# A change to a kernel

A Trainium2 kernel in Tile for eight cores. Each change is traced through the code before it is run; then its result is given, and at the end why.

## The inputs

From the reference program:

~~~python
D_MODEL = 1024
BATCH = 1
SEQ = 512
DEPTH = 2
N_MIXERS = 2
N_HGRN_LAYERS = (DEPTH + 1) // 2
N_HYENA_LAYERS = DEPTH // 2
HG_EXPAND = 128
HG_HEADS = D_MODEL // HG_EXPAND
HG_DK = HG_EXPAND
HG_DV = D_MODEL // HG_HEADS
HG_CHUNK = 64
HY_SHORT_CONV = 3
HY_FILTER_WIDTH = 64
HY_FILTER_INNER = 2
HY_EMB_DIM = 33
HY_BANDS = (HY_EMB_DIM - 1) // 2
HY_MAX_DECAY = math.log(1e-2) / 0.3
HY_MIN_DECAY = math.log(1e-2) / 1.5
D_FF = 4 * D_MODEL
NORM_EPS = 1e-6
kernel_name = "hybrid_hgrn2_hyena_adaln_encoder"
_drawn_inputs = setup_float32
def setup_float32(seed: int = 0) -> dict:
    key = jax.random.key(0)
    ks = jax.random.split(key, 24)
    D, NA, NB, W = D_MODEL, N_HGRN_LAYERS, N_HYENA_LAYERS, HY_FILTER_WIDTH
    nrm = lambda k, s: jax.random.normal(k, s, jnp.float32)
    return {
        "x": nrm(ks[0], (BATCH, SEQ, D)),
        "c": nrm(ks[1], (BATCH, D)),
        "ada_w": nrm(ks[2], (DEPTH, 2, D, 3 * D)) * (0.5 * D ** -0.5),
        "ada_b": nrm(ks[3], (DEPTH, 2, 3 * D)) * 0.02,
        "norm_g": 1.0 + 0.02 * nrm(ks[4], (DEPTH, 2, D)),
        "hg_w_in": nrm(ks[5], (NA, D, 5 * D)) * D ** -0.5,
        "hg_lower_bounds": nrm(ks[6], (2, NA, D)) * 0.1,
        "hg_norm_g": 1.0 + 0.02 * nrm(ks[7], (NA, HG_DV)),
        "hg_w_out": nrm(ks[8], (NA, D, D)) * D ** -0.5,
        "hy_w_in": nrm(ks[9], (NB, D, 3 * D)) * D ** -0.5,
        "hy_b_in": nrm(ks[10], (NB, 3 * D)) * 0.02,
        "hy_conv_w": nrm(ks[11], (NB, HY_SHORT_CONV, 3 * D)) * HY_SHORT_CONV ** -0.5,
        "hy_conv_b": nrm(ks[12], (NB, 3 * D)) * 0.02,
        "hy_filt_w_in": nrm(ks[13], (NB, HY_EMB_DIM, W)) * HY_EMB_DIM ** -0.5,
        "hy_filt_w_mid": nrm(ks[14], (NB, HY_FILTER_INNER, W, W)) * W ** -0.5,
        "hy_filt_b": nrm(ks[15], (NB, HY_FILTER_INNER + 1, W)) * 0.1,
        "hy_filt_freq": 1.0 + 0.1 * nrm(ks[16], (NB, W)),
        "hy_filt_w_out": nrm(ks[17], (NB, W, 2 * D)) * (0.05 * W ** -0.5),
        "hy_skip": nrm(ks[18], (NB, D)),
        "hy_w_out": nrm(ks[19], (NB, D, D)) * D ** -0.5,
        "mlp_w1": nrm(ks[20], (DEPTH, D, D_FF)) * D ** -0.5,
        "mlp_w2": nrm(ks[21], (DEPTH, D_FF, D)) * D_FF ** -0.5,
        "final_g": 1.0 + 0.02 * nrm(ks[22], (D,)),
    }
def setup_float32(seed=0):
    import zlib
    import numpy as np
    out = dict(_drawn_inputs(seed))
    spreads = {}
    factors = {'norm_g': 3.208,
     'hg_norm_g': 8.0,
     'hy_b_in': 5.838,
     'hy_conv_b': 5.377,
     'hy_filt_freq': 5.112,
     'final_g': 2.834}
    for name, (base, spread) in spreads.items():
        noise = np.random.default_rng([zlib.crc32(name.encode()), seed]).standard_normal(out[name].shape)
        drawn = base * np.exp(spread * noise) if base else spread * noise
        out[name] = __import__('jax').numpy.asarray(drawn.astype(out[name].dtype))
    for name, factor in factors.items():
        out[name] = (out[name] * factor).astype(out[name].dtype)
    return out
def setup_inputs():
    return {k: jnp.asarray(v).astype(jnp.bfloat16) for k, v in setup_float32(0).items()}
~~~

## The kernel

This version passes the check below. Parts that the changes do not touch are left out, as marked.

~~~python
import math
import ml_dtypes
import numpy as np
import concourse.bass as bass
from concourse import mybir
from concourse.libnrt import PhysicalAddress, get_dma_mask_from_physical, logical_to_physical_core_id
ALL = ("core_a", "core_b", "hbm")
G = [list(range(8))]
BF = mybir.dt.bfloat16
F32 = mybir.dt.float32
I32 = mybir.dt.int32
ACTF = mybir.ActivationFunctionType
OP = mybir.AluOpType
L = 512
EPS = 1e-6
def input_shard_spec():
    return {
        "ada_w": (None, None, None, ALL),
        "ada_b": (None, None, ALL),
        "mlp_w1": (None, None, ALL),
        "mlp_w2": (None, ALL, None),
    }
def _tables():
# ... lines 24 to 32 left out
    lay = lambda a: np.ascontiguousarray(a.reshape(4, 128, L).transpose(1, 0, 2)).astype(ml_dtypes.bfloat16)
    dft = np.stack([lay(cos), lay(sf), lay(si)], axis=1)
    t = np.linspace(0.0, 1.0, L, dtype=np.float32)
    bands = np.linspace(1e-4, 15.0, 16, dtype=np.float32)
# ... lines 37 to 48 left out
    m = np.ascontiguousarray(np.broadcast_to(m, (128, 6, 4, 32))).reshape(128, 6 * 128).astype(ml_dtypes.bfloat16)
    return dft, embT, deltas.reshape(8, 128), negt.astype(np.float32), ident, m
def kernel(tc, ins, outs):
    nc = tc.nc
    E = mybir.EngineType
    with tc.sbuf_pool(name="sb", bufs=1) as sb, tc.psum_pool(name="pp", bufs=8) as pp:
        with tc.manual_schedule(engines={E.PE, E.Activation, E.DVE, E.SP, E.Pool}):
            _body(tc, nc, ins, outs, sb, pp)
def _body(tc, nc, ins, outs, sb, pp):
    V, S, T, P = nc.vector, nc.scalar, nc.tensor, nc.gpsimd
    out = outs[0]
    dft_h, embT_h, del_h, negt_h, id_h, mask_h = _tables()
    dft_d = nc.inline_tensor(dft_h, name="t_dft")
    emb_d = nc.inline_tensor(embT_h, name="t_emb")
    del_d = nc.inline_tensor(del_h, name="t_del")
    negt_d = nc.inline_tensor(negt_h, name="t_negt")
    id_d = nc.inline_tensor(id_h, name="t_id")
    mask_d = nc.inline_tensor(mask_h, name="t_mask")
    dma = nc.sync.dma_start
    gdma = nc.gpsimd.dma_start
    tags = {}
    for t_, n_, names in (
        ("wd", 1, "win dft m1y0"),
        ("dgx", 1, "dg dgf"),
        ("wo", 1, "wo0 wo1 fin"),
# ... lines 74 to 95 left out
    def sbt(shape, dt, name):
        if name in tags:
            return sb.tile(shape, dt, name=name, tag=tags[name][0], bufs=tags[name][1])
        return sb.tile(shape, dt, name=name)
    def ps(dt=F32, name="ps"):
        return pp.tile([128, 512 if dt == F32 else 1024], dt, tag="ps", name=name)
    def ap(t, off, dims):
        b = t[:]
        return bass.AP(b.tensor, b.offset + off, [list(b.ap[0])] + [list(d) for d in dims])
    def act(o, i, f, **k):
        return S.activation(out=o, in_=i, func=f, **k)
    def after(d, inst):
        tc.add_manual_dep(d.ins, inst.ins.name, mybir.DependencyInfo(mybir.DependencyClass.Sync, mybir.DependencyReason.DATA), reason="load window")
# ... lines 109 to 118 left out
    aw = [sbt([128, 8, 384], BF, f"aw{i}") for i in range(4)]
    def load_aw(i):
        return dma(out=aw[i][:], in_=ins["ada_w"][i // 2, i % 2].rearrange("(k p) c -> p k c", p=128))
    wrm = sbt([128, 512], BF, "wrm")
    V.memset(wrm[:], 0.0)
    dma(out=xin[0][:], in_=ins["x"][0, 0:128, :])
    adma(out=xin[1][:], in_=ins["x"][0, 128:256, :])
    dma(out=xin[2][:], in_=ins["x"][0, 256:384, :])
    S.preload_act_table_set("silu_and_others")
    dma(out=crow[:], in_=ins["c"][0].rearrange("(k p) -> k p", p=128))
    dma(out=xin[3][:], in_=ins["x"][0, 384:512, :])
    dma(out=ident[:], in_=id_d[:])
    gdma(out=embT[:], in_=emb_d[:])
    gdma(out=fwin[:], in_=ins["hy_filt_w_in"][0])
    dma(out=frow[0:3, :], in_=ins["hy_filt_b"][0])
    dma(out=frow[3:4, :], in_=ins["hy_filt_freq"][:])
    dma(out=vrow[0:12, :], in_=ins["ada_b"][:].rearrange("a b (q p) -> (a b q) p", p=128))
    load_aw(0)
    dma(out=vrow[12:44, :], in_=ins["norm_g"][:].rearrange("a b (q p) -> (a b q) p", p=128))
    dma(out=vrow[44:45, :], in_=ins["hg_norm_g"][:])
    gdma(out=fwmid[:], in_=ins["hy_filt_w_mid"][0].rearrange("m a b -> a m b"))
    pid = nc.sync.partition_id()
    win = sbt([128, 5, 8, 128], BF, "win")
    def load_win(s):
        return dma(out=win[:, s, :, :], in_=ins["hg_w_in"][0].rearrange("(k p) (s h c) -> p k s h c", p=128, s=5, h=8)[:, :, s, bass.ds(pid, 1), :].rearrange("p k o c -> p k (o c)"))
    load_win(0)
    load_win(2)
# ... lines 146 to 155 left out
    def load_wo(i, deps=(), gs=range(4)):
        src = ins["hg_w_out" if i == 0 else "hy_w_out"][0].rearrange("(k p) c -> p k c", p=128)
        for g in gs:
            d = dma(out=wo[i][:, 2 * g:2 * g + 2, :], in_=src[:, 2 * g:2 * g + 2, :])
            for x_ in deps:
                after(d, x_)
    def load_w1(i, deps=()):
        s1 = ins["mlp_w1"][i].rearrange("(k p) c -> p k c", p=128)
        for g in range(2):
            d = dma(out=w1[i][:, 4 * g:4 * g + 4, :], in_=s1[:, 4 * g:4 * g + 4, :])
            for x_ in deps:
                after(d, x_)
    def load_w2(i, deps=()):
        s2 = ins["mlp_w2"][i].rearrange("(k p) c -> p k c", p=128)
        for g in range(2):
            d = dma(out=w2[i][:, 2 * g:2 * g + 2, :], in_=s2[:, 2 * g:2 * g + 2, :])
            for x_ in deps:
                after(d, x_)
    dft = sbt([128, 3, 4, 512], BF, "dft")
    def later_loads(gate):
        after(load_win(3), gate)
        load_win(1)
        load_aw(1)
        dma(out=maskt[:], in_=mask_d[:])
        load_win(4)
        load_aw(2)
        load_wo(0)
        dma(out=xmy[:], in_=ins["x"][0, bass.ds(pid * 64, 64), :])
        for r0, n_, src in (
            (8, 3, ins["hy_b_in"][0].rearrange("(s h c) -> s h c", s=3, h=8)),
            (11, 9, ins["hy_conv_w"][0].rearrange("j (s h c) -> (j s) h c", s=3, h=8)),
            (20, 3, ins["hy_conv_b"][0].rearrange("(s h c) -> s h c", s=3, h=8)),
        ):
            dma(out=vrowb[r0:r0 + n_, :], in_=src[:, bass.ds(pid, 1), :].rearrange("s o c -> s (o c)"))
        dma(out=vrowb[0:8, :], in_=ins["final_g"][:].rearrange("(q p) -> q p", p=128))
        dma(out=fwout[:], in_=ins["hy_filt_w_out"][0].rearrange("w (d h c) -> w d h c", d=2, h=8)[:, :, bass.ds(pid, 1), :].rearrange("w d o c -> w d (o c)"))
        dma(out=negt[:], in_=negt_d[:])
        dma(out=delb[:], in_=del_d[bass.ds(pid, 1), :].to_broadcast([128, 128]))
        dma(out=skb[:], in_=ins["hy_skip"][:].rearrange("o (h c) -> (o h) c", h=8)[bass.ds(pid, 1), :])
        load_w1(0)
    ones = sbt([128, 128], BF, "ones")
# ... lines 197 to 199 left out
    U = sbt([128, 3, 514], BF, "U")
    MAGIC = 12582912.0
# ... lines 202 to 206 left out
    def filt_mm(m, part):
        if part == 0:
            fil["p"] = ps()
        c = slice(128 * part, 128 * part + 128)
        T.matmul(fil["p"][0:64, c], lhsT=fm32[:, m - 1, :], rhs=fil["cur"][:, c], start=True, stop=True)
    def filt_mm0():
        fil["p"] = ps()
        T.matmul(fil["p"][0:64, :], lhsT=embw[:], rhs=embT[:], start=True, stop=True)
    def filt_a(m):
        p = fil["p"]
        ya = sbt([64, 512], F32, f"fya{m}")
        yb = sbt([64, 512], F32, f"fyb{m}")
        act(ya[:], p[0:64, :], ACTF.Identity, scale=fr[:], bias=fb[:, m:m + 1])
        fil["ya"], fil["yb"] = ya, yb
    def filt_r1(pool=False):
        act(fil["yb"][:], fil["ya"][:], ACTF.Identity, bias=mgc[:])
        if pool:
            return
        act(fil["yb"][:], fil["yb"][:], ACTF.Identity, bias=ngc[:])
    def filt_r2():
        ya, yb = fil["ya"], fil["yb"]
        P.tensor_tensor(out=ya[:], in0=yb[:], in1=ya[:], op=OP.subtract)
    def filt_b(m):
        hd = sbt([64, 512], F32 if m < 2 else BF, f"hd{m}")
        act(hd[:], fil["ya"][:], ACTF.Sin, scale=-6.283185)
        fil["cur"] = hd
    def allgather(dst, src):
        with tc.collective(replica_groups=G, shared_outs=[dst], sems=1) as cc:
            (recv,) = cc.sems
            inc = cc.remote_dma_broadcast_einops(dst, src, remote_sem=recv, repeat="R p f -> S p R f")
            cc.wait_inc(recv, inc, acquire=[dst])
    embw = sbt([33, 64], F32, "embw")
    P.tensor_copy(out=embw[:], in_=fwin[:])
# ... lines 240 to 245 left out
    def warm(n):
        p = ps()
        for _ in range(n):
            T.matmul(p[:], lhsT=wrm[:, 0:128], rhs=wrm[:], start=True, stop=True)
# ... lines 250 to 255 left out
    g0 = sbt([128, 8, 3], F32, "g0")
    cc0 = tc.collective(replica_groups=G, shared_outs=[g0[:]], sems=1)
    cc = cc0.__enter__()
    mhalf = sbt([128, 4], F32, "mhalf")
    P.memset(mhalf[:], -0.5)
    act(junk[:], xin[0][:], ACTF.Square, scale=sqc, accum_out=ss[:, 0:1])
    V.scalar_tensor_tensor(out=junk2[:], in0=xin[1][:], scalar=sqc * sqc, in1=xin[1][:], op0=OP.mult, op1=OP.mult, accum_out=ss[:, 1:2])
    act(junk[:], xin[2][:], ACTF.Square, scale=sqc, accum_out=ss[:, 2:3])
    act(junk[:, 0:512], xin[3][:, 0:512], ACTF.Square, scale=sqc, accum_out=ss[:, 3:4])
    V.scalar_tensor_tensor(out=junk2[:, 512:1024], in0=xin[3][:, 512:1024], scalar=sqc * sqc, in1=xin[3][:, 512:1024], op0=OP.mult, op1=OP.mult, accum_out=ss[:, 4:5])
    act(csil[:], pc_[:, 0:8], ACTF.Silu)
    rs0 = sbt([128, 4], F32, "rs0")
    P.tensor_tensor(out=ss[:, 3:4], in0=ss[:, 3:4], in1=ss[:, 4:5], op=OP.add)
    P.tensor_scalar(out=ss[:, 0:4], in0=ss[:, 0:4], scalar1=EPS, scalar2=None, op0=OP.add)
    P.tensor_tensor(out=rs0[:], in0=ss[:, 0:4], in1=mhalf[:], op=OP.pow)
    fvec = sbt([64, 4], F32, "fvec")
    V.tensor_copy(out=fvec[:], in_=pf_[0:64, 0:4])
    fr = sbt([64, 1], F32, "fr")
    V.tensor_scalar(out=fr[:], in0=fvec[:, 3:4], scalar1=1.0 / (2.0 * math.pi), scalar2=None, op0=OP.mult)
    fb = sbt([64, 3], F32, "fb")
    V.tensor_scalar(out=fb[:], in0=fvec[:, 0:3], scalar1=fr[:], scalar2=None, op0=OP.mult)
    filt_mm0()
    warm(6)
    xn = xin
    act(xn[3][:], xin[3][:], ACTF.Copy, scale=rs0[:, 3:4])
    filt_a(0)
    for t in range(3):
        V.tensor_scalar(out=xn[t][:], in0=xin[t][:], scalar1=rs0[:, t:t + 1], scalar2=None, op0=OP.mult)
    filt_r1(True)
    pt = ps(BF)
    T.transpose(pt[:, 0:45], vrow[:], ident[0:45, 0:45])
    vec = sbt([128, 45], F32, "vec")
    V.tensor_copy(out=vec[:], in_=pt[:, 0:45])
    p = ps()
    for q in range(3):
        for k in range(8):
            T.matmul(p[:, q:q + 1], lhsT=aw[0][:, k, q * 128:(q + 1) * 128], rhs=csil[:, k:k + 1], start=(k == 0), stop=(k == 7))
    m0 = sbt([128, 3], F32, "m0")
    V.tensor_tensor(out=m0[:], in0=p[:, 0:3], in1=vec[:, 0:3], op=OP.add)
    warm(2)
    inc = cc.remote_dma_broadcast_einops(g0[:], m0[:], remote_sem=cc.sems[0], repeat="R p f -> S p R f")
    cc.wait_inc(cc.sems[0], inc, acquire=[g0[:]])
    cc0.__exit__(None, None, None)
    P.tensor_scalar(out=fil["yb"][:], in0=fil["yb"][:], scalar1=ngc[0:64, :], scalar2=None, op0=OP.add)
    filt_r2()
    Amul = sbt([128, 4, 8], F32, "Amul")
    md = sbt([128, 4, 24], F32, "md")
    def finish_mod(i):
        V.scalar_tensor_tensor(out=Amul[:, i, :], in0=md[:, i, 8:16], scalar=1.0, in1=vec[:, 12 + 8 * i:20 + 8 * i], op0=OP.add, op1=OP.mult)
    hnT = [sbt([128, 2, 512], BF, f"hnT{b}") for b in range(4)]
    pts = []
    for b2 in range(4):
        pt = ps(BF)
        for j in range(2):
            o = 512 * j
            if b2 == 3 and j == 1:
                pt, o = ps(BF), 0
            for t in range(4):
                T.transpose(pt[:, o + t * 128:o + (t + 1) * 128], xn[t][:, (2 * b2 + j) * 128:(2 * b2 + j + 1) * 128], ident[:])
            pts.append(pt[:, o:o + 512])
    g_in = V.tensor_copy(out=md[:, 0, :], in_=g0[:].rearrange("p r q -> p (r q)"))
    finish_mod(0)
    later_loads(g_in)
    for b in range(8):
        b2, j = b // 2, b % 2
        if b in (2, 3, 6):
            act(hnT[b2][:, j, :], pts[b], ACTF.Identity, scale=Amul[:, 0, b:b + 1], bias=md[:, 0, b:b + 1])
        else:
            V.tensor_scalar(out=hnT[b2][:, j, :], in0=pts[b], scalar1=Amul[:, 0, b:b + 1], scalar2=md[:, 0, b:b + 1], op0=OP.mult, op1=OP.add)
    filt_b(0)
    def proj_mm(p, s):
        for k in range(8):
            T.matmul(p[:], lhsT=win[:, s, k, :], rhs=hnT[k // 2][:, k % 2, :], start=(k == 0), stop=(k == 7))
    F = sbt([128, 2, 512], F32, "F")
    Kt = sbt([128, 2, 2, 256], BF, "Kt")
    Qt = sbt([128, 2, 2, 256], BF, "Qt")
    def halves(a):
        return a.rearrange("p (h t) -> p h t", h=2)
    pq_ = ps()
    proj_mm(pq_, 0)
    q = sbt([128, 512], BF, "q")
    Kd = sbt([128, 512], BF, "Kd")
    act(q[:], pq_[:], ACTF.Silu)
    S.preload_act_table_set("sigmoid_and_others")
    for d in range(2):
        p = ps()
        proj_mm(p, 2 + d)
        act(F[:, d, :], p[:], ACTF.Sigmoid)
        act(Kt[:, :, d, :], halves(p[:]), ACTF.Sigmoid, scale=-1.0)
        V.tensor_tensor(out=Qt[:, :, 1 - d, :], in0=halves(q[:]), in1=halves(F[:, d, :]), op=OP.mult)
    V.tensor_tensor(out=halves(Kd[:]), in0=Kt[:, :, 0, :], in1=Kt[:, :, 1, :], op=OP.add)
    pv = ps()
    for t in range(4):
        for k in range(8):
            T.matmul(pv[:, t * 128:(t + 1) * 128], lhsT=hnT[k // 2][:, k % 2, t * 128:(t + 1) * 128], rhs=win[:, 1, k, :], start=(k == 0), stop=(k == 7))
    vt = sbt([128, 4, 128], BF, "vt")
    S.preload_act_table_set("silu_and_others")
    act(vt[:].rearrange("p t v -> p (t v)"), pv[:], ACTF.Copy)
    Ds = {1: (F, 512)}
    for h in (2, 4, 8, 16, 32, 64, 128):
        src, nb = Ds[h // 2]
        d2 = sbt([128, 2, nb // 2], F32, f"D{h}")
        P.tensor_tensor(out=d2[:], in0=ap(src, 0, [[nb, 2], [2, nb // 2]]), in1=ap(src, 1, [[nb, 2], [2, nb // 2]]), op=OP.mult)
        Ds[h] = (d2, nb // 2)
    EK, EQ = {}, {}
    for h in (4, 8, 16, 32, 64, 128):
        d_, nb = Ds[h]
        EK[h] = sb.tile([128, 512], BF, name=f"EK{h}", tag="EK", bufs=3)
        EQ[h] = sb.tile([128, 512], BF, name=f"EQ{h}", tag="EQ", bufs=3)
    def expand(h):
        d_, nb = Ds[h]
        vw = lambda t: t[:].rearrange("p (n e h) -> p n e h", e=2, h=h)
        act(vw(EK[h]), ap(d_, 1, [[2, nb // 2], [nb - 1, 2], [0, h]]), ACTF.Copy)
        P.tensor_copy(out=vw(EQ[h]), in_=ap(d_, nb + 1, [[2, nb // 2], [-(nb + 1), 2], [0, h]]))
    pg = ps()
    pgf = [lambda k=k: T.matmul(pg[:], lhsT=win[:, 4, k, :], rhs=hnT[k // 2][:, k % 2, :], start=(k == 0), stop=(k == 7)) for k in range(8)]
    m1 = sbt([128, 9], F32, "m1")
    pada = {1: ps()}
    def ada_fill(i, q, k):
        T.matmul(pada[min(i, 2)][:, 3 * (i - 1) + q:3 * (i - 1) + q + 1], lhsT=aw[i][:, k, q * 128:(q + 1) * 128], rhs=csil[:, k:k + 1], start=(k == 0), stop=(k == 7))
    af = {i: [lambda i=i, q_=q_, k=k: ada_fill(i, q_, k) for q_ in range(3) for k in range(8)] for i in (1, 2, 3)}
    l1 = [lambda i=i: filt_mm(1, i) for i in range(4)]
    l2 = [lambda i=i: filt_mm(2, i) for i in range(4)]
    slots = {
        (1, 0): l1[0:2],
        (1, 1): l1[2:4],
        (2, 0): pgf[0:1],
        (2, 1): pgf[1:2],
        (4, 0): pgf[2:3],
        (4, 1): pgf[3:4],
        (8, 0): pgf[4:5],
        (8, 1): pgf[5:6],
        (16, 0): l2[0:1] + af[1][:12],
        (16, 1): l2[1:2] + af[1][12:],
        (32, 0): l2[2:3],
        (32, 1): l2[3:4],
        (64, 0): pgf[6:7],
        (64, 1): pgf[7:8],
    }
    pm = [ps(), ps()]
    def active(t, h, off, n):
        return ap(t, off, [[2 * h, n // (2 * h)], [256 + h, 2], [1, h]])
    def masked(lev, h, hf):
        p, c0 = pm[lev // 3], (lev % 3) * 128
        for i in (2 * hf, 2 * hf + 1):
            for d in range(2):
                for j in range(4):
                    o = 128 * i + 32 * j
                    ov = p[32 * j:32 * j + 32, c0 + 32 * i:c0 + 32 * i + 32].rearrange("p (n e h) -> p n e h", e=2, h=h)[:, :, 1 - d, :]
                    w = slice(o - 256 * hf, o - 256 * hf + 32)
                    qv = Qt[:, hf, 1 - d, w].rearrange("p (n e h) -> p n e h", e=2, h=h)[:, :, 1 - d, :]
                    T.matmul(ov, lhsT=Kt[:, hf, d, w], rhs=qv, start=True, stop=True, tile_position=(0, 32 * j))
    for i in range(4):
        for j in range(4):
            o = 128 * i + 32 * j
            T.matmul(pm[0][32 * j:32 * j + 32, 32 * i:32 * i + 32], lhsT=Kd[:, o:o + 32], rhs=q[:, o:o + 32], start=True, stop=True, tile_position=(0, 32 * j))
    AT = [None] * 4
    def wide(h, hf):
        for blk in range(512 // (2 * h)):
            l0 = blk * 2 * h
            if h < 256 and l0 // 256 != hf:
                continue
            r0 = l0 + h
            for (s0, t0, sl) in ((l0, r0, 0), (r0, l0, 1)):
                m = min(h, 128)
                for si in range(0, h, m):
                    s_ = s0 + si
                    T.matmul(AT[s_ // 128][s_ % 128:s_ % 128 + m, t0:t0 + h], lhsT=Kt[:, s_ // 256, sl, s_ % 256:s_ % 256 + m], rhs=Qt[:, t0 // 256, 1 - sl, t0 % 256:t0 % 256 + h], start=True, stop=True, tile_position=(0, s_ % 128))
    def update(h, hf):
        o = 256 * hf
        if h <= 2:
            d_, nb = Ds[h]
            nh = 256 // (2 * h)
            b0 = hf * (256 // h)
            dk = ap(d_, b0 + 1, [[2, nh], [nb - 1, 2], [0, h]])
            dq = ap(d_, b0 + nb + 1, [[2, nh], [-(nb + 1), 2], [0, h]])
        else:
            vw = lambda t: t[:, o:o + 256].rearrange("p (n e h) -> p n e h", e=2, h=h)
            dk, dq = vw(EK[h]), vw(EQ[h])
        V.tensor_tensor(out=active(Kt, h, 2 * o, 256), in0=active(Kt, h, 2 * o, 256), in1=dk, op=OP.mult)
        V.tensor_tensor(out=active(Qt, h, 2 * o, 256), in0=active(Qt, h, 2 * o, 256), in1=dq, op=OP.mult)
    sm = sbt([128, 6, 128], BF, "sm")
    def mask_mul(g):
        V.tensor_tensor(out=sm[:, 3 * g:3 * g + 3, :].rearrange("p l c -> p (l c)"), in0=pm[g][:, 0:384], in1=maskt[:, 384 * g:384 * g + 384], op=OP.mult)
    expand(4)
    gt = sbt([128, 512], BF, "gt")
    dec = [sbt([128, 128], F32, f"dec{t}") for t in range(4)]
    lev = 1
    h = 1
    while h < 256:
        for hf in range(2):
            if h <= 16:
                masked(lev, h, hf)
            else:
                wide(h, hf)
            update(h, hf)
            for f_ in slots.get((h, hf), ()):
                f_()
            if (h, hf) == (1, 1):
                filt_a(1)
                filt_r1()
                expand(8)
                expand(16)
                filt_r2()
        if h <= 16:
            lev += 1
        if h == 2:
            mask_mul(0)
        if h == 16:
            mask_mul(1)
            AT = [ps(), ps(), ps(), ps()]
        if h == 1:
            g1 = sbt([128, 8, 3], F32, "g1")
            cc1 = tc.collective(replica_groups=G, shared_outs=[g1[:]], sems=1)
            cc = cc1.__enter__()
        if h == 4:
            filt_b(1)
        if h in (4, 8, 16):
            expand({4: 32, 8: 64, 16: 128}[h])
        if h == 32:
            filt_a(2)
            filt_r1()
            m1i = V.tensor_tensor(out=m1[:, 0:3], in0=pada[1][:, 0:3], in1=vec[:, 3:6], op=OP.add)
            after(load_aw(3), m1i)
            for i in range(2):
                dma(out=dft[:, i, :, :], in_=dft_d[:, i])
            inc = cc.remote_dma_broadcast_einops(g1[:], m1[:, 0:3], remote_sem=cc.sems[0], repeat="R p f -> S p R f")
            cc.wait_inc(cc.sems[0], inc, acquire=[g1[:]])
            cc1.__exit__(None, None, None)
            filt_r2()
        if h == 64:
            act(gt[:], pg[:], ACTF.Silu)
            filt_b(2)
        if h == 128:
            for i in range(4):
                for l in range(6):
                    for j in range(4):
                        T.matmul(AT[i][32 * j:32 * j + 32, 128 * i + 32 * j:128 * i + 32 * j + 32], lhsT=ident[:, 32 * j:32 * j + 32], rhs=sm[:, l, 32 * i:32 * i + 32], start=(l == 0), stop=(l == 5), tile_position=(0, 32 * j))
        h *= 2
    Pf = sbt([128, 4, 128], BF, "Pf")
    Mf = sbt([128, 4, 128], BF, "Mf")
    sk = sbt([1, 128], F32, "sk")
    pT = {}
    def taps_mm():
        hd2 = fil["cur"]
        for t in range(4):
            if t % 2 == 0:
                pT[t] = ps()
            T.matmul(pT[t - t % 2][:, 256 * (t % 2):256 * (t % 2) + 256], lhsT=hd2[:, t * 128:(t + 1) * 128], rhs=fwout[:].rearrange("w d c -> w (d c)"), start=True, stop=True)
    bcol = {}
    def bias_cols(sl, li):
        p = ps()
        for f in range(4):
            for k in range(8):
                T.matmul(p[:, f:f + 1], lhsT=w1[li][:, k, f * 128:(f + 1) * 128], rhs=shb[:, sl, k:k + 1], start=(k == 0), stop=(k == 7))
        bcol[sl] = (sbt([128, 4], F32, f"bcol{sl}"), p)
    def bias_evac(sl):
        c_, p = bcol[sl]
        V.tensor_copy(out=c_[:], in_=p[:, 0:4])
    wide(256, 0)
    ptx = ps(BF)
    for b in range(8):
        T.transpose(ptx[:, b * 64:(b + 1) * 64], xmy[:, b * 128:(b + 1) * 128], ident[0:64, 0:64])
    xT = sbt([128, 8, 64], F32, "xT")
    As = sbt([128, 4, 512], BF, "As")
    for hf in range(2):
        c = slice(256 * hf, 256 * hf + 256)
        for i in range(4):
            if i % 2 == 0:
                act(As[:, i, c], AT[i][:, c], ACTF.Copy)
            else:
                V.tensor_copy(out=As[:, i, c], in_=AT[i][:, c])
    S.preload_act_table_set("natural_log_exp_and_others")
    act(xT[:].rearrange("p b t -> p (b t)"), ptx[:, 0:512], ACTF.Copy)
    shb = sbt([128, 4, 8], BF, "shb")
    V.tensor_copy(out=md[:, 1, :], in_=g1[:].rearrange("p r q -> p (r q)"))
    finish_mod(1)
    V.tensor_copy(out=shb[:, 1, :], in_=md[:, 1, 0:8])
    osq = sbt([128, 512], BF, "osq")
    oc = sbt([128, 512], F32, "oc")
    lnt = sbt([128, 512], F32, "lnt")
    og = sbt([128, 512], F32, "og")
    osb = sbt([128, 512], BF, "osb")
    pqs = []
    P.tensor_copy(out=sk[:], in_=skb[:])
    hcol = [slice(0, 256), slice(256, 512)]
    for hf in range(2):
        po = ps()
        for i in range(4):
            T.matmul(po[:, 0:256], lhsT=vt[:, i, :], rhs=As[:, i, hcol[hf]], start=(i == 0), stop=(i == 3))
        V.tensor_copy(out=oc[:, hcol[hf]], in_=po[:, 0:256])
        V.tensor_tensor(out=osq[:, hcol[hf]], in0=oc[:, hcol[hf]], in1=oc[:, hcol[hf]], op=OP.mult)
    bias = {}
    bias_cols(1, 0)
    for hf in range(2):
        pq = ps()
        pqs.append(pq)
        T.matmul(pq[:, 0:256], lhsT=ones[:], rhs=osq[:, hcol[hf]], start=True, stop=True)
        V.scalar_tensor_tensor(out=og[:, hcol[hf]], in0=oc[:, hcol[hf]], scalar=vec[:, 44:45], in1=gt[:, hcol[hf]], op0=OP.mult, op1=OP.mult)
    for hf in range(2):
        act(lnt[:, hcol[hf]], pqs[hf][:, 0:256], ACTF.Ln, scale=1.0 / 128, bias=epst[:])
        act(lnt[:, hcol[hf]], lnt[:, hcol[hf]], ACTF.Exp, scale=-0.5)
    bias_evac(1)
    for hf in range(2):
        osi = V.tensor_tensor(out=osb[:, hcol[hf]], in0=og[:, hcol[hf]], in1=lnt[:, hcol[hf]], op=OP.mult)
    after(dma(out=dft[:, 2, :, :], in_=dft_d[:, 2]), osi)
    ptb = ps(BF)
    T.transpose(ptb[:, 0:23], vrowb[:], ident[0:23, 0:23])
    taps_mm()
    for t in range(4):
        act(dec[t][:], delb[:], ACTF.Exp, scale=negt[:, t:t + 1])
    dg = sbt([128, 9, 128], BF, "dg")
    vecb = sbt([128, 23], F32, "vecb")
    def shift_mm(sl, nblk, wap):
        p = ps()
        for f in range(nblk):
            for k in range(8):
                T.matmul(p[:, f:f + 1], lhsT=wap(k, f), rhs=shb[:, sl, k:k + 1], start=(k == 0), stop=(k == 7))
        return p
    tmc = [0]
    class Normed:
        def __init__(self, cc, sems, sl, nm, inv):
            self.inv = inv
            self.cc, self.sems, self.sl, self.nm = cc, sems, sl, nm
            self.xa = sbt([128, 8, 64], BF, nm + "xa")
            self.sq = sbt([128, 8, 64], BF, nm + "sq")
            self.p = None
        def base(self, xi):
            self.xiA = sbt([128, 8, 64], F32, self.nm + "xiA")
            P.tensor_tensor(out=self.xiA[:], in0=xi[:], in1=ap(Amul, self.sl * 8, [[1, 8], [0, 64]]), op=OP.mult)
        def update(self, p, pc, gx, go, xi, xo):
            b = slice(2 * pc, 2 * pc + 2)
            tmc[0] += 1
            todo = [(self.xa[:, b, :], gx, self.xiA[:, b, :]), (xo[:, b, :], go, xi[:, b, :])]
            if self.inv and pc == 3:
                todo.reverse()
            tms = []
            for i, (_, g_, _) in enumerate(todo):
                tm = sb.tile([128, 2, 64], F32, name=f"mt{tmc[0]}{'ab'[i]}", tag="mt", bufs=4)
                tms.append(tm)
                V.tensor_tensor(out=tm[:], in0=p[:, 0:128].rearrange("p (b t) -> p b t", b=2), in1=g_, op=OP.mult)
            for tm, (o_, _, i_) in zip(tms, todo):
                V.tensor_tensor(out=o_, in0=tm[:], in1=i_, op=OP.add)
        def piece(self, xo, pc):
            b = 2 * pc
            act(self.sq[:, b:b + 2, :], xo[:, b:b + 2, :], ACTF.Square)
            dst = self.ha[pc]
            inc = self.cc.remote_dma_broadcast_einops(dst[:], self.xa[:, b:b + 2, :].rearrange("p b t -> p (b t)"), remote_sem=self.sems[pc], repeat="R p f -> S p R f")
            self.cc.wait_inc(self.sems[pc], inc, acquire=[dst[:]])
        def stat_mm(self, pc):
            if self.p is None:
                self.p = ps()
            for b in (2 * pc, 2 * pc + 1):
                T.matmul(self.p[:, 0:64], lhsT=ones[:], rhs=self.sq[:, b, :], start=(b == 0), stop=(b == 7))
        def finish(self):
            l = sbt([128, 64], F32, self.nm + "l")
            r = sbt([128, 64], F32 if self.inv else BF, self.nm + "r")
            act(l[:], self.p[:, 0:64], ACTF.Ln, scale=1.0 / 1024, bias=epst[:])
            act(r[:], l[:], ACTF.Exp, scale=-0.5 if self.inv else 0.5)
            if not self.inv:
                self.r2 = sbt([128, 64], F32, self.nm + "r2")
                act(self.r2[:], l[:], ACTF.Exp, scale=-1.0)
                self.r2g = sbt([128, 8, 64], F32, self.nm + "r2g")
            inc = self.cc.remote_dma_broadcast_einops(self.rf[:], r[:], remote_sem=self.sems[4], repeat="R p f -> S p R f")
            self.cc.wait_inc(self.sems[4], inc, acquire=[self.rf[:]])
        def gate_scale(self):
            P.tensor_tensor(out=self.r2g[:], in0=ap(self.r2, 0, [[0, 8], [1, 64]]), in1=ap(md, self.sl * 24 + 16, [[1, 8], [0, 64]]), op=OP.mult)
        def k(self, kk):
            return self.ha[kk // 2][:, :, (kk % 2) * 64:(kk % 2) * 64 + 64]
        def rstd(self):
            return self.rf[:].rearrange("p r t -> p (r t)")
    def alloc_norm(nm, inv):
        return [sbt([128, 8, 128], BF, f"{nm}ha{p_}") for p_ in range(4)], sbt([128, 8, 64], F32 if inv else BF, nm + "rf")
    def mixer_tail(osrc, w, xi, sl, nm, xname, li, mid=None, gap=None, pre=None, extra=None):
        orc = sbt([128, 8, 64], BF, nm + "orc")
        ha, rf = alloc_norm(nm, False)
        xo = sbt([128, 8, 64], F32, xname)
        nn = Normed(None, None, sl + 1, nm, False)
        nn.ha, nn.rf = ha, rf
        nn.base(xi)
        gA = sbt([128, 8], F32, nm + "gA")
        V.tensor_tensor(out=gA[:], in0=md[:, sl, 16:24], in1=Amul[:, sl + 1, :], op=OP.mult)
        with tc.collective(replica_groups=G, shared_outs=[orc[:], rf[:]] + [t_[:] for t_ in ha] + ([extra[0]] if extra else []), sems=7 if extra else 6) as cc:
            inc = cc.remote_dma_broadcast_einops(orc[:], osrc.rearrange("p (s t) -> p s t", s=8), remote_sem=cc.sems[5], rearrange="R p S f -> S p R f")
            cc.wait_inc(cc.sems[5], inc, acquire=[orc[:]])
            nn.cc, nn.sems = cc, cc.sems
            if mid:
                mid()
            if extra:
                inc = cc.remote_dma_broadcast_einops(extra[0], extra[1], remote_sem=cc.sems[6], repeat="R p f -> S p R f")
                cc.wait_inc(cc.sems[6], inc, acquire=[extra[0]])
            for pc in range(4):
                p = ps()
                for j in range(2):
                    b = 2 * pc + j
                    for r in range(8):
                        T.matmul(p[:, j * 64:(j + 1) * 64], lhsT=w[:, r, b * 128:(b + 1) * 128], rhs=orc[:, r, :], start=(r == 0), stop=(r == 7))
                if gap:
# ... lines 654 to 664 left out
    def mlp_first(nn, li):
        pf = [ps() for _ in range(4)]
        for f in range(4):
            for k in range(2):
                T.matmul(pf[f][:].rearrange("p (r t) -> p r t", r=8), lhsT=w1[li][:, k, f * 128:(f + 1) * 128], rhs=nn.k(k), start=(k == 0), stop=False)
        return pf
    def mlp_up(nn, li, pf, bias, nm, early=None, mid=None):
# ... lines 672 to 682 left out
        def square(f):
            V.tensor_tensor(out=hT[:, f, :], in0=rls[f][:], in1=rls[f][:], op=OP.mult)
        def tok(a, h):
            return a.rearrange("p (s t) -> p s t", s=8)[:, :, 32 * h:32 * h + 32]
        for f in range(3 + (li == 0)):
            V.scalar_tensor_tensor(out=pf[f][:], in0=nn.rstd(), scalar=bias[:, f:f + 1], in1=pf[f][:], op0=OP.mult, op1=OP.add)
            rl = sbt([128, 512], BF, f"rl{li * 4 + f}")
            rls.append(rl)
# ... lines 691 to 695 left out
        else:
            rl = sbt([128, 512], BF, "rl7")
            for h in range(2):
                V.scalar_tensor_tensor(out=tok(pf[3][:], h), in0=tok(nn.rstd(), h), scalar=bias[:, 3:4], in1=tok(pf[3][:], h), op0=OP.mult, op1=OP.add)
                act(tok(rl[:], h), tok(pf[3][:], h), ACTF.Relu)
                if h == 0:
# ... lines 702 to 704 left out
    def mlp(nn, li, pf, bias, xi, sl, nm, nxt, early=None, mid=None, late=None, late2=None):
# ... lines 706 to 715 left out
        so += [rf[:]] + [t_[:] for t_ in ha]
        with tc.collective(replica_groups=G, shared_outs=so, sems=9) as cc:
            nn2.cc, nn2.sems = cc, cc.sems[4:]
            nn2.ha, nn2.rf = ha, rf
            pw = {}
            def w2mm(b, fs):
                if b not in pw:
                    pw[b] = ps()
                for f in fs:
                    T.matmul(pw[b][:], lhsT=w2[li][:, f, b * 128:(b + 1) * 128], rhs=hT[:, f, :], start=(f == 0), stop=(f == 3))
            def send(pc):
                for j in range(2):
                    src = pw.pop(2 * pc + j)[:].rearrange("p (s t) -> p s t", s=8)
                    if j == 1:
                        act(yP[pc][:, :, j, :], src, ACTF.Copy)
                    else:
                        V.tensor_copy(out=yP[pc][:, :, j, :], in_=src)
                inc = cc.remote_dma_broadcast_einops(yR[pc][:], yP[pc][:].rearrange("p s b t -> p s (b t)"), remote_sem=cc.sems[pc], rearrange="R p S f -> S p R f")
                cc.wait_inc(cc.sems[pc], inc, acquire=[yR[pc][:]])
            def reduce(pc):
                p = ps()
                for r in range(8):
                    T.matmul(p[:, 0:128], lhsT=ident[:], rhs=yR[pc][:, r, :], start=(r == 0), stop=(r == 7))
                b = 2 * pc
                nn2.update(p, pc, r2gA[:, b:b + 2, :], nn.r2g[:, b:b + 2, :], xi, xo)
                nn2.piece(xo, pc)
                if pc == 2:
                    late(nn2)
# ... lines 744 to 768 left out
    def odd_taps(ts):
        for t in ts:
            V.tensor_tensor(out=Mf[:, t, :], in0=hfs[t][:, 0, :], in1=hfs[t][:, 1, :], op=OP.subtract)
    def filter_taps():
        for t in range(4):
            p = pT[t - t % 2][:, 256 * (t % 2):256 * (t % 2) + 256]
            hf = sbt([128, 2, 128], F32, f"hf{t}")
            hfs.append(hf)
            V.tensor_tensor(out=hf[:], in0=p.rearrange("p (d c) -> p d c", d=2), in1=ap(dec[t], 0, [[0, 2], [1, 128]]), op=OP.mult)
            if t == 0:
                P.memset(hf[0:1, 1, :], 0.0)
                P.tensor_tensor(out=hf[0:1, 0, :], in0=hf[0:1, 0, :], in1=sk[:], op=OP.add)
        for t in (1, 2, 3, 0):
            hf = hfs[t]
            P.tensor_tensor(out=Pf[:, t, :], in0=hf[:, 0, :], in1=hf[:, 1, :], op=OP.add)
    def mlp0_early():
        V.tensor_copy(out=md[:, 2:4, :].rearrange("p i (r q) -> p i r q", r=8), in_=g2[:].rearrange("p r (i q) -> p i r q", i=2))
        finish_mod(2)
        finish_mod(3)
        V.tensor_copy(out=shb[:, 2:4, :], in_=md[:, 2:4, 0:8])
        for j in range(9):
            P.tensor_scalar(out=dg[:, j, :], in0=ident[:], scalar1=vecb[:, 11 + j:12 + j], scalar2=None, op0=OP.mult)
    def load_b(inst):
        load_w2(0, (inst,))
        for s in range(3):
            dma(out=hw[:, s, :, :], in_=ins["hy_w_in"][0].rearrange("(k p) (s h c) -> p k s h c", p=128, s=3, h=8)[:, :, s, bass.ds(pid, 1), :].rearrange("p k o c -> p k (o c)"))
    Hr = sbt([128, 512], BF, "Hr")
    Hs = sbt([128, 512], BF, "Hs")
    Hr2 = sbt([128, 512], BF, "Hr2")
    spp = {}
    def spec_part(pc):
        which, src = (0, Pf) if pc < 2 else (1, Mf)
        if pc % 2 == 0:
            spp[which] = ps()
        for kb in (2 * (pc % 2), 2 * (pc % 2) + 1):
            for t in (1, 2, 3, 0):
                T.matmul(spp[which][:, kb * 128:(kb + 1) * 128], lhsT=dft[:, which, t, kb * 128:(kb + 1) * 128], rhs=src[:, t, :], start=(t == 1), stop=(t == 0))
    def spec_evac():
        pn = ps()
        for t in range(4):
            T.matmul(pn[0:1, 0:128], lhsT=dft[:, 1, t, 0:1], rhs=Pf[:, t, :], start=(t == 0), stop=(t == 3))
        act(Hr[:], spp[0][:], ACTF.Copy, scale=1.0 / 512)
        act(Hr2[:], spp[0][:], ACTF.Copy, scale=1.0 / 512)
        act(Hs[:], spp[1][:], ACTF.Copy, scale=1.0 / 512)
        V.tensor_scalar(out=Hr[0:1, 0:128], in0=Hr[0:1, 0:128], scalar1=0.5, scalar2=None, op0=OP.mult)
        V.memset(Hs[0:1, 0:128], 0.0)
        V.tensor_scalar(out=Hr2[0:1, 0:128], in0=pn[0:1, 0:128], scalar1=1.0 / 1024, scalar2=None, op0=OP.mult)
    g2 = sbt([128, 8, 6], F32, "g2")
    def mid0():
        pada[2] = ps()
        for i in (2, 3):
            for f_ in af[i]:
                f_()
        V.tensor_tensor(out=m1[:, 3:9], in0=pada[2][:, 3:9], in1=vec[:, 6:12], op=OP.add)
        filter_taps()
        act(vecb[:], ptb[:, 0:23], ACTF.Copy)
        warm(1)
    def gap0(pc):
        if pc > 0:
            spec_part(pc - 1)
        if pc in (1, 2):
            odd_taps(((1, 2), (3, 0))[pc - 1])
    nn, x1, up = mixer_tail(osb[:], wo[0], xT, 0, "n1", "x1", 0, mid=mid0, gap=gap0, pre=lambda: spec_part(3), extra=(g2[:], m1[:, 3:9]))
    spec_evac()
    cb = sbt([128, 3], F32, "cb")
    def hy_bias_mm():
        bias[2] = shift_mm(2, 3, lambda k, f: hw[:, f, k, :])
    def hy_bias():
        bb = sbt([128, 3], F32, "bias2")
        ws = sbt([128, 3], F32, "ws")
        V.tensor_tensor(out=bb[:], in0=bias[2][:, 0:3], in1=vecb[:, 8:11], op=OP.add)
        V.tensor_tensor(out=ws[:], in0=vecb[:, 11:14], in1=vecb[:, 14:17], op=OP.add)
        V.tensor_tensor(out=ws[:], in0=ws[:], in1=vecb[:, 17:20], op=OP.add)
        V.tensor_tensor(out=ws[:], in0=ws[:], in1=bb[:], op=OP.mult)
        V.tensor_tensor(out=cb[:], in0=ws[:], in1=vecb[:, 20:23], op=OP.add)
        for c_ in (0, 513):
            V.tensor_scalar(out=U[:, :, c_:c_ + 1], in0=bb[:].rearrange("p (s o) -> p s o", o=1), scalar1=-1.0, scalar2=None, op0=OP.mult)
    pu = {}
    def hw_mm(nn_, ss, k0, k1):
        for s in ss:
            if s not in pu:
                pu[s] = ps()
            for k in range(k0, k1):
                m_ = T.matmul(pu[s][:].rearrange("p (r t) -> p r t", r=8), lhsT=hw[:, s, k, :], rhs=nn_.k(k), start=(k == 0), stop=(k == 7))
        return m_
    def hy_late(nn_):
        hy_bias_mm()
        hw_mm(nn_, (1,), 0, 2)
    def hy_early(nn_):
        hy_bias()
        hw_mm(nn_, (2, 0), 0, 2)
    def mid_m0(inst):
        load_b(inst)
        load_wo(1, (), (0,))
# ... lines 863 to 872 left out
    def u_evac(s):
        V.tensor_tensor(out=U[:, s, 1:513], in0=pu[s][:], in1=nn.rstd(), op=OP.mult)
    def conv(s, parts=1):
        p = [ps() for _ in range(parts)]
        n = 512 // parts
        for h in range(parts):
            for j in range(3):
                T.matmul(p[h][:, 0:n], lhsT=dg[:, 3 * j + s, :], rhs=U[:, s, j + n * h:j + n * h + n], start=(j == 0), stop=(j == 2))
        return p
# ... lines 882 to 888 left out
    for h in range(2):
        c = slice(256 * h, 256 * h + 256)
        act(x1c[:, c], pc1[:, c], ACTF.Identity, bias=cb[:, 1:2])
        V.scalar_tensor_tensor(out=zc[:, c], in0=pc2[h][:, 0:256], scalar=cb[:, 2:3], in1=x1c[:, c], op0=OP.add, op1=OP.mult)
    for h in range(2):
        for t in (2 * h, 2 * h + 1):
# ... lines 895 to 905 left out
    for hf in range(2):
        c = slice(256 * hf, 256 * hf + 256)
        for which in range(2):
            p = ps()
            for kb in (2 * hf, 2 * hf + 1):
                for t in range(4):
                    T.matmul(p[:, (kb % 2) * 128:(kb % 2) * 128 + 128], lhsT=dft[:, which, t, kb * 128:(kb + 1) * 128], rhs=zT[:, t, :], start=(t == 0), stop=(t == 3))
            act(zb[which][:, c], p[:, 0:256], ACTF.Copy)
        kc = slice(2 * hf, 2 * hf + 2)
        V.tensor_tensor(out=pr[0][:, c], in0=zb[0][:, c], in1=Hr[:, c], op=OP.mult)
        P.tensor_tensor(out=pr[2][:, c], in0=zb[0][:, c], in1=Hs[:, c], op=OP.mult)
        if hf == 1:
            V.tensor_tensor(out=Ys[:, 0:2, :].rearrange("p a b -> p (a b)"), in0=pr[2][:, 0:256], in1=pr[3][:, 0:256], op=OP.add)
        V.tensor_tensor(out=pr[1][:, c], in0=zb[1][:, c], in1=Hs[:, c], op=OP.mult)
        V.tensor_tensor(out=pr[3][:, c], in0=zb[1][:, c], in1=Hr2[:, c], op=OP.mult)
        V.tensor_tensor(out=Yr[:, kc, :].rearrange("p a b -> p (a b)"), in0=pr[0][:, c], in1=pr[1][:, c], op=OP.subtract)
    V.tensor_tensor(out=Ys[:, 2:4, :].rearrange("p a b -> p (a b)"), in0=pr[2][:, 256:512], in1=pr[3][:, 256:512], op=OP.add)
    (pc0,) = conv(0)
    act(x0c[:], pc0[:], ACTF.Identity, bias=cb[:, 0:1])
    ym = sbt([128, 512], BF, "ym")
    py = [ps(), ps()]
    for y_, d_ in ((Yr, 0), (Ys, 2)):
        for kb in range(2):
            for h in range(2):
                T.matmul(py[h][:, 0:256], lhsT=y_[:, kb, :], rhs=dft[:, d_, kb, 256 * h:256 * h + 256], start=(d_ == 0 and kb == 0), stop=False)
    for h in range(2):
        for y_, d_ in ((Yr, 0), (Ys, 2)):
            for kb in (2, 3):
                T.matmul(py[h][:, 0:256], lhsT=y_[:, kb, :], rhs=dft[:, d_, kb, 256 * h:256 * h + 256], start=False, stop=(d_ == 2 and kb == 3))
        V.tensor_tensor(out=ym[:, 256 * h:256 * h + 256], in0=py[h][:, 0:256], in1=x0c[:, 256 * h:256 * h + 256], op=OP.mult)
    def mid1():
        bias_cols(3, 1)
        bias_evac(3)
        warm(4)
# ... lines 940 to 945 left out
    def mid_m1(inst):
        load_w2(1, (inst,))
    hT = mlp_up(nn, 1, up, bcol[3][0], "m1", mid=mid_m1)
    cuts = ((0, 32), (32, 16), (48, 16))
    big = sbt([128, 2, 2048], BF, "m1y0")
# ... lines 951 to 955 left out
    xf = [sbt([32, 1024], BF, f"xf{i}") for i in range(3)]
    with tc.collective(replica_groups=G, shared_outs=yR + [fin[:]], sems=6) as cc:
        def w2_send(q):
            o, n = cuts[q]
# ... lines 960 to 962 left out
            def mm(g, j, fs):
                b = g * per + j
                for f in fs:
                    T.matmul(
                        pw[g][:, j * 8 * n:(j + 1) * 8 * n].rearrange("p (s t) -> p s t", s=8),
                        lhsT=w2[1][:, f, b * 128:(b + 1) * 128],
                        rhs=hT[:, f, :].rearrange("p (s t) -> p s t", s=8)[:, :, o:o + n],
                        start=(f == 0),
                        stop=(f == 3),
                    )
# ... lines 973 to 976 left out
            for g in range(nb):
# ... lines 978 to 983 left out
                else:
                    act(dst, src, ACTF.Copy)
            inc = cc.remote_dma_broadcast_einops(
                yR[q].rearrange("p (r f) -> p r f", r=8), yP[q].rearrange("p (s f) -> p s f", s=8), remote_sem=cc.sems[q], rearrange="R p S f -> S p R f"
            )
            cc.wait_inc(cc.sems[q], inc, acquire=[yR[q]])
        def reduce(q):
            o, n = cuts[q]
# ... lines 992 to 996 left out
            V.tensor_tensor(out=tm[:], in0=p[:, 0:8 * n].rearrange("p (b t) -> p b t", b=8), in1=nn.r2g[:, :, c], op=OP.mult)
            V.tensor_tensor(out=xo3[:, :, c], in0=tm[:], in1=x3[:, :, c], op=OP.add)
            if q < 2:
                act(fsq[:, :, c], xo3[:, :, c], ACTF.Square)
            else:
                V.tensor_tensor(out=fsq[:, :, c], in0=xo3[:, :, c], in1=xo3[:, :, c], op=OP.mult)
        def norm_rows(q):
            o, n = cuts[q]
            p, pt = ps(), [ps(), ps()]
            for g in range(2):
                for b in range(4 * g, 4 * g + 4):
                    T.matmul(pt[g][0:n, (b % 4) * 128:(b % 4 + 1) * 128], lhsT=xo3[:, b, o:o + n], rhs=dgf[:, b, :], start=True, stop=True)
                if g == 0:
                    for b in range(8):
                        T.matmul(p[0:n, 0:1], lhsT=fsq[:, b, o:o + n], rhs=ones[:, 0:1], start=(b == 0), stop=(b == 7))
            act(frs[q][0:n, :], p[0:n, 0:1], ACTF.Ln, scale=1.0 / 1024, bias=epst[0:n, :])
            act(frs[q][0:n, :], frs[q][0:n, :], ACTF.Exp, scale=-0.5)
            return pt
        def rows_out(q, pt):
            o, n = cuts[q]
            V.tensor_scalar(out=xf[q][0:n, 0:512], in0=pt[0][0:n, :], scalar1=frs[q][0:n, :], scalar2=None, op0=OP.mult)
            act(xf[q][0:n, 512:1024], pt[1][0:n, :], ACTF.Copy, scale=frs[q][0:n, :])
        def to_rank0(q, stores):
            o, n = cuts[q]
            for arm in tc.SwitchCoreId([mybir.EngineType.Pool, mybir.EngineType.SP], n=256):
# ... lines 1022 to 1024 left out
                pa = PhysicalAddress.from_phys(phys[0], node_id=arm.node_id_4)
                cc.remote_dma(fin[o:o + n, rank, :], xf[q][0:n, :], remote_sem=cc.sems[3 + q], pid=pa.pnc, routing_id=pa.rid, dma_engine_mask=masks[rank])
                if rank == 0:
                    for i in stores:
                        c = slice(cuts[i][0], cuts[i][0] + cuts[i][1])
                        if i == 0:
                            for i_ in (0, 1):
                                cc.wait_inc(cc.sems[3 + i_], sum(m.bit_count() for m in masks), acquire=[fin[cuts[i_][0]:cuts[i_][0] + cuts[i_][1]]])
                        elif i == 2:
                            cc.wait_inc(cc.sems[3 + i], sum(m.bit_count() for m in masks), acquire=[fin[c]])
                        for c0 in range(c.start, c.stop, 16):
                            dma(out=outv[c0:c0 + 16], in_=fin[c0:c0 + 16])
        w2_send(0)
        w2_send(1)
# ... lines 1039 to 1052 left out
~~~

## The check

Each version is built for the chip and then run in the instruction-level simulator with its race detector on. The run must end, and the outputs must be finite and agree with the reference within bounds. A version can fail by a data race, a semaphore race, a deadlock, NaN or inf, wrong values, a read of memory that it has not written, or a refusal by the build. The simulator fills memory that was never written with NaN and refuses most reads of bytes that still belong to an earlier tile. Tile gives a tile its slot at its first write; tiles of one tag take their slots in the order in which the code first writes them, while other ready work may be reordered; a deadlock over slots is found when the kernel is built. The race detector takes semaphore waits and drains, with what follows from them, as order. Queue order serves between TensorE's matmuls and transposes, except in the row-tile case below; on another engine it does not order a compute instruction's write after an earlier compute instruction's read, whatever the distance. It also counts as data races, when nothing orders them, two engines on one PSUM bank and 32-partition quadrant, reads included; two matmuls from different row tiles of one tiling mode into one bank and quadrant; and two Pool instructions in which different Q7 cores both read or both write the same 16 partitions, the cores being counted from each operand's start partition. A wait on an engine's compute instruction covers its earlier compute instructions. Most reads of SBUF or PSUM bytes last written under another tensor's name are refused, padding included.

## Change 1, to the kernel above

~~~diff
--- before.py
+++ after.py
@@ -385,12 +385,12 @@
         (4, 1): pgf[3:4],
         (8, 0): pgf[4:5],
         (8, 1): pgf[5:6],
-        (16, 0): l2[0:1] + af[1][:12],
-        (16, 1): l2[1:2] + af[1][12:],
-        (32, 0): l2[2:3],
-        (32, 1): l2[3:4],
-        (64, 0): pgf[6:7],
-        (64, 1): pgf[7:8],
+        (16, 0): pgf[6:7] + af[1][:12],
+        (16, 1): pgf[7:8] + af[1][12:],
+        (32, 0): l2[0:1],
+        (32, 1): l2[1:2],
+        (64, 0): l2[2:3],
+        (64, 1): l2[3:4],
     }
     pm = [ps(), ps()]
     def active(t, h, off, n):
@@ -463,6 +463,14 @@
             mask_mul(0)
         if h == 16:
             mask_mul(1)
+            m1i = V.tensor_tensor(out=m1[:, 0:3], in0=pada[1][:, 0:3], in1=vec[:, 3:6], op=OP.add)
+            after(load_aw(3), m1i)
+            for i in range(2):
+                dma(out=dft[:, i, :, :], in_=dft_d[:, i])
+            inc = cc.remote_dma_broadcast_einops(g1[:], m1[:, 0:3], remote_sem=cc.sems[0], repeat="R p f -> S p R f")
+            cc.wait_inc(cc.sems[0], inc, acquire=[g1[:]])
+            cc1.__exit__(None, None, None)
+            act(gt[:], pg[:], ACTF.Silu)
             AT = [ps(), ps(), ps(), ps()]
         if h == 1:
             g1 = sbt([128, 8, 3], F32, "g1")
@@ -472,20 +480,10 @@
             filt_b(1)
         if h in (4, 8, 16):
             expand({4: 32, 8: 64, 16: 128}[h])
-        if h == 32:
+        if h == 64:
             filt_a(2)
             filt_r1()
-            m1i = V.tensor_tensor(out=m1[:, 0:3], in0=pada[1][:, 0:3], in1=vec[:, 3:6], op=OP.add)
-            after(load_aw(3), m1i)
-            for i in range(2):
-                dma(out=dft[:, i, :, :], in_=dft_d[:, i])
-            inc = cc.remote_dma_broadcast_einops(g1[:], m1[:, 0:3], remote_sem=cc.sems[0], repeat="R p f -> S p R f")
-            cc.wait_inc(cc.sems[0], inc, acquire=[g1[:]])
-            cc1.__exit__(None, None, None)
             filt_r2()
-        if h == 64:
-            act(gt[:], pg[:], ACTF.Silu)
-            filt_b(2)
         if h == 128:
             for i in range(4):
                 for l in range(6):
@@ -525,6 +523,7 @@
                 act(As[:, i, c], AT[i][:, c], ACTF.Copy)
             else:
                 V.tensor_copy(out=As[:, i, c], in_=AT[i][:, c])
+    filt_b(2)
     S.preload_act_table_set("natural_log_exp_and_others")
     act(xT[:].rearrange("p b t -> p (b t)"), ptx[:, 0:512], ACTF.Copy)
     shb = sbt([128, 4, 8], BF, "shb")
~~~

### Trace

1. The diff, hunk by hunk.
- `slots`: the last two `pgf` matmuls (bank `pg`, reading `win[:, 4]` and `hnT`) move from h = 64 to h = 16. The four `l2` matmuls (bank `fil["p"]`, reading `hd1`) move from (16,0)..(32,1) to (32,0)..(64,1).
- `if h == 16`: gains `m1i`, `load_aw(3)`, two `dft` loads, the g1 broadcast with its wait on `cc.sems[0]`, the exit of `cc1`, and the Silu from `pg` to `gt`, all between `mask_mul(1)` and the creation of `AT`.
- `if h == 32` becomes `if h == 64`: keeps `filt_a(2)`, `filt_r1()`, `filt_r2()`. The collective block, Silu and `filt_b(2)` leave.
- After the `As` evacuation: `filt_b(2)` is added before the `natural_log_exp_and_others` preload.
No new tile, shape or constant appears.

2. `pg` accumulation. `pgf[k]` uses `start=(k == 0), stop=(k == 7)`. The new order is k = 0,1 at h = 2, k = 2,3 at h = 4, k = 4,5 at h = 8, and k = 6 and 7 at (16,0) and (16,1). All eight run once, in order. Could another `start=True` clear the bits in between? The Trainium skill's PSUM page says a first matmul clears its own bank's bits over the written quadrants. `pm`, `pada[1]` and `fil["p"]` are separate live tiles of one full bank each, so `pg`'s bits stay. The Silu follows k = 7 in the code and reads a finished sum.

3. `pada[1]` and `m1i`. `af[1]` holds 24 lambdas: 12 at (16,0) and 12 at (16,1). The first 12 are q = 0 (8) and half of q = 1 (4); the second 12 complete q = 1 and q = 2. Group q = 1 is split across two trips, but no other matmul enters that bank between. `m1i` comes after both trips and reads columns 0:3, all written. Column index 3*(1-1)+q agrees. `vec[:, 3:6]` was written before the loop.

4. The handle `cc`. Is it `cc1` when the block runs at h = 16? `cc = cc1.__enter__()` runs at the end of h = 1; nothing printed between rebinds `cc`. `g1` is created there too. The broadcast sends `m1[:, 0:3]` after `m1i`; the wait acquires `g1[:]`; the exit runs once. The only reader of `g1`, the copy into `md[:, 1, :]`, remains after the loop. Each core's send precedes its own wait, so no core waits for a peer that waits before sending. The semaphore has the one broadcast and the one wait it had before.

5. What stands behind that wait? If the waiting engine is Pool, the next Pool work is `expand(128)`'s copy into `EQ[128]`, read first at `update(128, ...)`. Nothing needed for the send depends on it: `m1i` needs PE through (16,1) and DVE through `mask_mul(1)`, which need EK/EQ of 4, 8 and 16 at most. `expand(32)` and `expand(64)` were issued at h = 4 and h = 8. The `EK` tag with 3 slots is unaffected: EK[128] takes the slot of EK[16], whose last read `update(16, 1)` precedes it. Delay only, no cycle.

6. The `wd` tag, one slot for `win`, `dft`, `m1y0`. The first `dft` write needs every reader of `win` finished. `win` readers are `proj_mm`, the `pv` group and `pgf`; the last is now `pgf[7]` at (16,1), ahead of the two loads in code. The SP queue may stall on it, but PE through (16,1) needs nothing issued after those loads. Previously two `pgf` reads stood later than the loads; now none does. The read-before-overwrite edge is on tile `win`'s release.

7. `aw[3]`. `after(load_aw(3), m1i)` still orders the load behind `m1i`, which stands behind all `aw[1]` reads. `aw[3]` is read in `mid0`, much later. The tag lines are left out; a slot still occupied would delay the SP queue.

8. Bank count, 8 slots. At h = 16: `pm[1]`, `pg`, `pada[1]`, and possibly `pm[0]` pending = 4. At (32,0) `wide` writes AT[0] and AT[1], then `l2[0]` writes `fil["p"]`; at (32,1) AT[2] and AT[3] follow. New tiles are 5; the older ones released by `mask_mul(0)`, `mask_mul(1)`, `m1i` and the Silu all have consumers earlier in code. Even with `pm[1]`, `pg` and `pada[1]` lingering, the total is 8, and none of those consumers depends on AT. After h = 64 `filt_a(2)` frees `fil["p"]`; `ptx` then makes 5 with AT. No slot cycle forms.

9. The third filter layer. Does `filt_mm(2, i)` see the right operands? `fil["cur"]` is set to `hd1` by `filt_b(1)` at the end of h = 4, before (32,0). Part 0 allocates the bank at (32,0); parts 1, 2, 3 write columns 128:256, 256:384 and 384:512 at (32,1), (64,0), (64,1). `filt_a(2)` at the end of h = 64 reads all 512 columns of partitions 0:64, all written. No other filter call overwrites `fil["p"]` between.

10. `filt_b(2)` later. It reads `fil["ya"]`, written by `filt_a(2)` on ACT and then by `filt_r2` on Pool. Cross-engine order comes from the tile dependency on `fya2`. It sets `fil["cur"]` to `hd2` before `taps_mm()`, which follows `osi`. So the taps use `hd2` in bf16, not `hd1`.

11. Activation tables. Sin ran under `silu_and_others` at h = 4 and again runs before the preload of the log/exp set; `Copy` for `As` does not require another set. The skill's ScalarE page also says the back end puts a load before any activation that needs one. Values are unaffected.

12. Tags with hidden members. Could a new first-write order over `gt`, `fya2`, `fyb2` and `hd2` form a slot cycle? Tag lines are partly left out. If `gt` and `fya2` shared a single slot, the old order would already have blocked: the Silu on ACT would wait for `filt_b(2)`, which stood behind it on the same queue. The same holds for `hd2` and `As`: `As` would have waited on `taps_mm`, which stands downstream of it. The sharings that would make this order lock are thus excluded for those pairs; other members are not printed.

13. Longer lifetime of `hd1`, read until (64,1). PE reaches (64,1) needing DVE `update(32)`, whose EK/EQ[32] were written at h = 4. It needs nothing that is behind a possible waiter for `hd1`. Operands are legal as before: Pool touches no PSUM in the moved lines.

14. Weighing. No fault follows from the printed lines. The riskiest access is the earlier `dft` load into `win`'s only slot, closed by `(16, 1): pgf[7:8] + af[1][12:]`, which now puts the last `win` read ahead of it. The residual doubt is the hidden tag list. The forecast is that the version passes.

Verdict before the run: it passes the check (chance of passing: 89 in 100).

### Result

The version passed the check.

## Why change 1 passed

A near version read memory that it had not written, or went out of bounds:

~~~text
concourse.bass_interp.WorkerFailure: Worker process crashed during simulation: 1 (exit code 1), 2 (exit code 1), 3 (exit code 1), 4 (exit code 1), 5 (exit code 1), 6 (exit code 1), 7 (exit code 1), 8 (exit code 1)
Worker 1 raised RuntimeError: Attempt to read data for psum tensor ps_445 (id: 19) accessed memory that's potentially conflicting with
- ps_343 (line 101, id: 14)
(The other workers' errors are in this exception's `raised`, and on stderr.)
~~~

From that version to this one:

~~~diff
--- before.py
+++ after.py
@@ -464,4 +464,12 @@
         if h == 16:
             mask_mul(1)
+            m1i = V.tensor_tensor(out=m1[:, 0:3], in0=pada[1][:, 0:3], in1=vec[:, 3:6], op=OP.add)
+            after(load_aw(3), m1i)
+            for i in range(2):
+                dma(out=dft[:, i, :, :], in_=dft_d[:, i])
+            inc = cc.remote_dma_broadcast_einops(g1[:], m1[:, 0:3], remote_sem=cc.sems[0], repeat="R p f -> S p R f")
+            cc.wait_inc(cc.sems[0], inc, acquire=[g1[:]])
+            cc1.__exit__(None, None, None)
+            act(gt[:], pg[:], ACTF.Silu)
             AT = [ps(), ps(), ps(), ps()]
         if h == 1:
@@ -473,12 +481,4 @@
         if h in (4, 8, 16):
             expand({4: 32, 8: 64, 16: 128}[h])
-            m1i = V.tensor_tensor(out=m1[:, 0:3], in0=pada[1][:, 0:3], in1=vec[:, 3:6], op=OP.add)
-            after(load_aw(3), m1i)
-            for i in range(2):
-                dma(out=dft[:, i, :, :], in_=dft_d[:, i])
-            inc = cc.remote_dma_broadcast_einops(g1[:], m1[:, 0:3], remote_sem=cc.sems[0], repeat="R p f -> S p R f")
-            cc.wait_inc(cc.sems[0], inc, acquire=[g1[:]])
-            cc1.__exit__(None, None, None)
-            act(gt[:], pg[:], ACTF.Silu)
         if h == 64:
             filt_a(2)
~~~

The moved block reads `pada[1][:, 0:3]`. All 24 `ada_fill` matmuls that write those columns run at (16, 0) and (16, 1), through `af[1][:12]` and `af[1][12:]`. The line that keeps the change right is `if h == 16:`, under which `m1i` now stands: it runs once, after both trips. At that point `pg` also holds all eight `pgf` terms for the Silu.

In the near version the same block was indented under `if h in (4, 8, 16):`, after `expand(...)`. It therefore ran first at h = 4. By then `pgf[0:4]` had written `pg`, but no `af[1]` matmul had touched `pada[1]`. With nothing yet written under its own name, that read hit a bank whose bytes were another tile's. The message says this: a read for `ps_445` met memory conflicting with `ps_343`. The message does not name the variable, but the block reads only two PSUM tiles, and `pg` had been written over its whole bank by then, so `ps_445` is `pada[1]`. The rule comes from the check's text: most reads of bytes that still belong to an earlier tile are refused. The near version also repeats the send and `cc1.__exit__` at h = 8 and 16, and takes the Silu of a partial sum at h = 4 and 8; the message reports none of these.

On a chip. No chip run of this version is shown, and a pass in the simulator leaves that open.

The trace in hindsight. The forecast was right. Step 3 decided it: 12 and 12 lambdas, with `m1i` after both. Step 2 closes the same risk for `pg`.

Step 5 ends "Delay only, no cycle". The wait itself brings no delay either: `cc.wait_inc(cc.sems[0], inc, acquire=[g1[:]])`, without block_collective, executes nothing and holds no engine. Later accesses to `g1` wait, and the first is the copy into `md[:, 1, :]` after the loop. Step 4's argument about a core's "own wait" rests on the same misreading; its conclusion stands.

In step 11, that Sin belongs to `silu_and_others` is a guess; the skill's statement that loads are inserted carries that step. Steps 7 and 12 touch left-out tag lines; the pass settles their slot doubt.

To carry over. When a block that reads PSUM sums is moved inside a loop, list every trip on which its new enclosing condition holds, and check that on the first of them the matmuls feeding each sum have already run.
